# A change to a kernel

A Trainium2 kernel in raw Bass. Each change is traced through the code before it is run; then its result is given, and at the end why.

## The inputs

From the reference program:

~~~python
D_MODEL = 1024
BATCH = 1
SEQ = 512
DEPTH = 2
CHUNK = 64
Q_BLOCK = 128
ROPE_THETA = 10000.0
NORM_EPS = 1e-6
A_HEADS = 4
A_QK_DIM = 64
A_V_DIM = 2 * A_QK_DIM
B_HEADS = 8
B_Q_RANK = 256
B_KV_RANK = 128
B_NOPE_DIM = 64
B_ROPE_DIM = 32
B_V_DIM = 64
C_HEADS = 16
C_HEAD_DIM = 64
C_WIDTH = C_HEADS * C_HEAD_DIM
A_Q_COLS = A_HEADS * 2 * A_QK_DIM
A_V_COLS = A_HEADS * A_V_DIM
AB_IN_SPLITS = (A_Q_COLS, A_Q_COLS, A_V_COLS, B_Q_RANK, B_KV_RANK, B_ROPE_DIM)
AB_IN_DIM = sum(AB_IN_SPLITS)
AB_OUT_DIM = A_HEADS * A_V_DIM + B_HEADS * B_V_DIM
D_FF = ((8 * D_MODEL // 3 + 255) // 256) * 256
N_EVEN = (DEPTH + 1) // 2
N_ODD = DEPTH // 2
kernel_name = "hybrid_diff_mla_stickbreak_trunk"
_drawn_inputs = setup_inputs
def setup_inputs(seed: int = 0) -> dict:
    key = jax.random.key(seed)
    keys = list(jax.random.split(key, 32))
    def dense(shape, fan_in):
        return jax.random.normal(keys.pop(), shape, jnp.float32) * fan_in ** -0.5
    def gain(shape):
        return 1.0 + 0.02 * jax.random.normal(keys.pop(), shape, jnp.float32)
    return {
        "x": jax.random.normal(keys.pop(), (BATCH, SEQ, D_MODEL), jnp.float32),
        "norm_mix": gain((DEPTH, D_MODEL)),
        "norm_ffn": gain((DEPTH, D_MODEL)),
        "ab_w_in": dense((N_EVEN, D_MODEL, AB_IN_DIM), D_MODEL),
        "a_q_norm": gain((N_EVEN, A_QK_DIM)),
        "a_k_norm": gain((N_EVEN, A_QK_DIM)),
        "a_lambda": 0.1 * jax.random.normal(keys.pop(), (N_EVEN, 4, A_QK_DIM), jnp.float32),
        "a_out_norm": gain((N_EVEN, A_V_DIM)),
        "b_q_a_norm": gain((N_EVEN, B_Q_RANK)),
        "b_w_q_b": dense((N_EVEN, B_Q_RANK, B_HEADS * (B_NOPE_DIM + B_ROPE_DIM)), B_Q_RANK),
        "b_kv_a_norm": gain((N_EVEN, B_KV_RANK)),
        "b_w_kv_b": dense((N_EVEN, B_KV_RANK, B_HEADS * (B_NOPE_DIM + B_V_DIM)), B_KV_RANK),
        "b_q_nope_norm": gain((N_EVEN, B_NOPE_DIM)),
        "b_q_rope_norm": gain((N_EVEN, B_ROPE_DIM)),
        "b_k_nope_norm": gain((N_EVEN, B_NOPE_DIM)),
        "b_k_rope_norm": gain((N_EVEN, B_ROPE_DIM)),
        "ab_w_out": dense((N_EVEN, AB_OUT_DIM, D_MODEL), AB_OUT_DIM),
        "c_w_in": dense((N_ODD, D_MODEL, 3 * C_WIDTH), D_MODEL),
        "c_w_out": dense((N_ODD, C_WIDTH, D_MODEL), C_WIDTH),
        "ffn_w_gate": dense((DEPTH, D_MODEL, D_FF), D_MODEL),
        "ffn_w_up": dense((DEPTH, D_MODEL, D_FF), D_MODEL),
        "ffn_w_down": dense((DEPTH, D_FF, D_MODEL), D_FF),
    }
def setup_inputs(seed=0):
    import zlib
    import numpy as np
    out = dict(_drawn_inputs(seed))
    spreads = {}
    factors = {'norm_ffn': 3.15,
     'a_q_norm': 4.466,
     'a_k_norm': 5.018,
     'a_out_norm': 4.832,
     'b_q_a_norm': 8.0,
     'b_kv_a_norm': 8.0,
     'b_q_nope_norm': 8.0,
     'b_q_rope_norm': 8.0,
     'b_k_nope_norm': 8.0,
     'b_k_rope_norm': 8.0}
    for name, (base, spread) in spreads.items():
        noise = np.random.default_rng([zlib.crc32(name.encode()), seed]).standard_normal(out[name].shape)
        drawn = base * np.exp(spread * noise) if base else spread * noise
        out[name] = jnp.asarray(drawn.astype(out[name].dtype))
    for name, factor in factors.items():
        out[name] = (out[name] * factor).astype(out[name].dtype)
    return out
~~~

## The kernel

This version passes the check below. Parts that the changes do not touch are left out, as marked.

~~~python
import math
import numpy as np
import concourse.bass as bass
from concourse import mybir
F32 = mybir.dt.float32
F32R = mybir.dt.float32r
ALU = mybir.AluOpType
ACT = mybir.ActivationFunctionType
AX = mybir.AxisListType.X
P = 128
D = 1024
SEQ = 512
KT = D // P
# ... lines 14 to 23 left out
C_PAIRS = C_HEADS // 2
# ... lines 25 to 37 left out
FFN_HALF = 2 * HALF_F + KT
G_C = G_FFN0 + 2 * FFN_HALF
G_OUT1 = G_C + 3 * C_PAIRS
G_FFN1 = G_OUT1 + KT
# ... lines 42 to 45 left out
TO = [sum(TW[:b]) for b in range(NB)]
TWS = sum(TW)
# ... lines 48 to 80 left out
def width_of(g):
# ... lines 82 to 85 left out
    for first in (G_FFN0, G_FFN1):
        if first <= g < first + 2 * FFN_HALF and (g - first) % FFN_HALF >= 2 * HALF_F:
            return W_DOWN
    return W_IN
def trunk(nc, xt, w_ab, w_in, w_down, mats, masks_a, masks_c, tabs, rows, vecs, out):
    cursor = [nc.sbuf_base]
    def place(name, shape, dt, at=None):
        size = 4 * int(np.prod(shape[1:]))
        off = cursor[0] if at is None else at
        off = (off + 31) // 32 * 32
        t = nc.alloc_sbuf_tensor_at(name, list(shape), dt, offset=off)
        if at is None:
            cursor[0] = off + size
        return t, off + size
    def pair(name, shape, at=None):
        a, end = place(name + "_hi", shape, F32R, at)
        b, end = place(name + "_lo", shape, F32R, None if at is None else end)
# ... lines 103 to 105 left out
    (whi, wlo), _ = pair("w", [P, WSLOTS, W_DOWN])
# ... lines 107 to 120 left out
    vb0 = cursor[0]
# ... lines 122 to 136 left out
    assert vb0 == phase0 + 2 * half + 4 * B_HEADS * NB * (B_QK + B_NOPE)
    latn, end = place("latn", [P, NB, LAT], F32, at=phase0 + half // 2)
    assert end <= phase0 + half - 4 * 2 * NB * B_ROPE
    t2b, _ = place("t2b", [P, 2 * NB * B_ROPE], F32, at=phase0 + half - 4 * 2 * NB * B_ROPE)
    lat_sq, end = place("lat_sq", [P, NB, LAT], F32, at=phase0 + half)
    bk_sq, end = place("bk_sq", [P, 2, 4 * B_NOPE], F32, at=phase0 + half + half // 2)
    pj_sq, end = place("pj_sq", [P, SEQ], F32, at=phase0 + 2 * half - 4 * SEQ)
    bq_sq, end = place("bq_sq", [P, 2, 4 * B_QK], F32, at=phase0 + half // 2)
    rawt, end = place("rawt", [P, NB * 2 * (A_DIM + B_ROPE)], F32, at=q0)
    rawg, end = place("rawg", [P, 4 * (A_DIM + B_ROPE)], F32, at=end)
    rawm, end = place("rawm", [P, 2, 256], F32, at=end)
    assert end <= q0 + 4 * B_HEADS * NB * B_QK
    (qlhi, qllo), end = pair("ql", [P, 2, SEQ], at=pt0)
    (kvhi, kvlo), end = pair("kvl", [P, SEQ], at=end)
    assert end <= bq0
    krs, end = place("krs", [P, NB, B_ROPE], F32, at=r0)
    krpad, end = place("krpad", [P, NB, B_QK], F32, at=end)
    assert end <= r0 + 4 * SEQ
    qa, _ = place("qa", [P, 2, NB, 4 * A_DIM], F32, at=phase0)
    ka, _ = place("ka", [P, 2, NB, 4 * A_DIM], F32, at=phase0 + half)
    vsize = 4 * NB * 2 * P
    kb0 = q0 + 4 * B_HEADS * NB * B_QK
    vahi = [place(f"va{n}_hi", [P, NB, 2 * P], F32R, at=at)[0] for n, at in enumerate((q0, q0 + vsize))]
    valo = [place(f"va{n}_lo", [P, NB, 2 * P], F32R, at=at)[0] for n, at in enumerate((kb0, q0 + 2 * vsize))]
    (akhi, aklo), end = pair("ak", [P, SEQ], at=bq0)
    (aqhi, aqlo), end = pair("aq", [P, 2, SEQ], at=end)
    assert end <= bq0 + 4 * (4 * SEQ + 4 * NB * A_DIM + 4 * NB * B_ROPE)
# ... lines 164 to 170 stand in the diff
    end = phase0 + 64 + 2 * 4 * HALF_F * SEQ
    fy, end = place("fy", [P, SEQ], F32, at=end)
    fs, end = place("fs", [P, SEQ], F32, at=end)
    fu, end = place("fu", [P, SEQ], F32, at=end)
    fa, end = place("fa", [P, SEQ], F32, at=end)
    assert end <= vb0 + 512
    c0 = phase0 + 2 * 4 * KT * SEQ
    (cqhi, cqlo), end = pair("cq", [P, 2, SEQ], at=c0)
    ck, end = place("ck", [P, 2, SEQ], F32R, at=end)
    cv, end = place("cv", [P, NB, 2, P], F32R, at=end)
    cyq, end = place("cyq", [P, SEQ], F32, at=end)
    cyk, end = place("cyk", [P, SEQ], F32, at=end)
    cyv, end = place("cyv", [P, SEQ], F32, at=end)
    cmats, end = place("cmats", [P, 2, P], F32R, at=end)
    csmask, end = place("csmask", [P, 2, 256], F32R, at=end)
    (cz0, cz0lo), end = pair("cs0", [P, TWS], at=end)
    (cz1, cz1lo), end = pair("cs1", [P, TWS], at=end)
    cshi, cslo = (cz0, cz1), (cz0lo, cz1lo)
    ca0, end = place("ca0", [P, TWS], F32, at=end)
    ca1, end = place("ca1", [P, TWS], F32, at=end)
    ca = (ca0, ca1)
    cs, end = place("cs", [P, TWS], F32, at=end)
    co, _ = place("co", [P, SEQ], F32, at=end)
    assert end + 4 * SEQ <= nc.sbuf_usable_end, end
    crawm, end = place("crawm", [P, 768], F32, at=end - 4 * TWS)
    bank = [nc.alloc_psum_tensor(f"bank{i}", [P, SEQ], F32) for i in range(8)]
    sems = {}
    def S(name):
        if name not in sems:
            sems[name] = nc.alloc_semaphore(name)
        return sems[name]
# ... lines 202 to 209 left out
    def is_first(u):
        return isinstance(u, int) and u == 0
    def as3(ap, k):
        return ap if isinstance(k, int) else ap.rearrange("p (o n) -> p o n", o=1)
    def at_norm(n, what, value):
        return S("norm_" + what), value + n * {"sq": KT, "hi": KT, "lo": KT, "sum": KT - 1}.get(what, 1)
    def at_net(L, what, value):
        return S("net_" + what), value + L * 2 * (KT if what == "x" else HALF_F)
    def slot(g_static):
        return g_static % WSLOTS
    def load_chunk(sp, g, s, src, width):
        wait(sp, "w_lo", g - (WSLOTS - 1))
        sp.dma_start(wraw[:, s, 0:width], src).then_inc(S(f"w_in{s}"), 16)
    def split_hi(act, g, s, use, width=W_IN):
        act.wait_ge(S(f"w_in{s}"), 16 * use)
        wait(act, "chunk_done", g - (WSLOTS - 1))
        nc.scalar.activation(whi[:, s, 0:width], wraw[:, s, 0:width], ACT.Copy).then_inc(S("w_hi"), 1)
    def hi_static(act, g):
        if g < N_CHUNKS:
            split_hi(act, g, slot(g), g // WSLOTS + 1, width_of(g))
    def hi_at(act, g0, i, step):
        split_hi(act, g0 + i * step, slot(g0), g0 // WSLOTS + 1 + i * (step // WSLOTS))
    def split_lo(pool, g, s, width):
        pool.wait_ge(S("w_hi"), g + 1)
        nc.gpsimd.tensor_tensor(wlo[:, s, 0:width], wraw[:, s, 0:width], whi[:, s, 0:width],
                                ALU.subtract).then_inc(S("w_lo"), 1)
# ... lines 236 to 251 stand in the diff
        for kt in tiles:
            w = slice(kt * P, (kt + 1) * P)
            for n, (a, o) in enumerate(((whi, src_hi), (whi, src_lo), (wlo, src_hi))):
                last = nc.tensor.matmul(out_bank, a[:, slot(g), w], o[kt], start=(kt == 0 and n == 0),
                                        stop=(kt == len(src_hi) - 1 and n == 2))
        if kt == len(src_hi) - 1:
            last.then_inc(S("chunk_done"), 1)
    h_hi = [hhi[:, k, :] for k in range(KT)]
    h_lo = [hlo[:, k, :] for k in range(KT)]
    m_hi = [mhi[:, k, :] for k in range(KT)]
    m_lo = [mlo[:, k, :] for k in range(KT)]
    SUM = {n: i for i, n in enumerate(("x", "o0", "o1", "o2", "o3", "n1", "n2", "n3"))}
    ROOT = {n: i for i, n in enumerate(("lat", "b0", "b1", "q0", "k0", "k1", "q1", "o0", "o1", "o2", "o3", "n1", "n2",
                                        "n3"))}
    SPREAD = {n: i for i, n in enumerate(("o0", "o1", "o2", "o3", "n1", "n2", "n3"))}
    def rs_sum_pe(sources, cols, nh, b):
        for i in range(NB):
            for n, (src, rows) in enumerate(sources):
                last = nc.tensor.matmul(bank[b][:, i * nh:(i + 1) * nh], src[0:rows, i * P:(i + 1) * P],
                                        cols[0:rows, :], start=(n == 0), stop=(n == len(sources) - 1))
        last.then_inc(S("rs_sum"), 1)
    def rs_mean_dve(dve, name, scale, b):
        dve.wait_ge(S("rs_sum"), SUM[name] + 1)
        nc.vector.tensor_scalar(tiny[:, T_M:T_M + NB], bank[b][:, 0:NB], scale, EPS, ALU.mult,
                                ALU.add).then_inc(S("rs_mean"), 1)
    def rs_act(act, name, n):
        r = ROOT[name]
        m, y = tiny[:, T_M:T_M + n], tiny[:, T_Y:T_Y + n]
        act.wait_ge(S("rs_mean"), r + 1)
        nc.scalar.activation(y, m, ACT.Ln).then_inc(S("rs_ln"), 1)
        act.wait_ge(S("rs_ln"), r + 1)
        nc.scalar.activation(y, y, ACT.Exp, scale=-0.5).then_inc(S("rs_exp"), 1)
    def rs_newton_dve(dve, name, n, at):
        r = ROOT[name]
        m, y, a = (tiny[:, t:t + n] for t in (T_M, T_Y, T_A))
        dve.wait_ge(S("rs_exp"), r + 1)
        nc.vector.scalar_tensor_tensor(a, m, -0.5, y, ALU.mult, ALU.mult).then_inc(S("rs_step"), 1)
        dve.wait_ge(S("rs_step"), 2 * r + 1)
        nc.vector.tensor_tensor(a, a, y, ALU.mult).then_inc(S("rs_step"), 1)
        dve.wait_ge(S("rs_step"), 2 * r + 2)
        nc.vector.scalar_tensor_tensor(tiny[:, at:at + n], a, 1.5, y, ALU.add, ALU.mult).then_inc(S("rs_root"), 1)
    def rs_spread_pe(pe, name, b):
        pe.wait_ge(S("rs_root"), ROOT[name] + 1)
        for i in range(NB):
            z = tiny[:, Z_O + i:Z_O + i + 1]
            last = nc.tensor.matmul(bank[b][:, i * P:(i + 1) * P], z.broadcast_to([P, P]), M["ident"], start=True,
                                    stop=True)
        last.then_inc(S("rs_spread"), 1)
# ... lines 300 to 308 stand in the diff
                                       ALU.mult, ALU.subtract).then_inc(S("norm_lo"), 1)
    def norm_pool(pool, n, d):
        if d == 0:
            return
# ... lines 313 to 319 stand in the diff
            return
# ... lines 321 to 327 stand in the diff
        rs_sum_pe([(ssum, P)], M["ones"][:, 0:1], 1, b)
    def norm_rstd_dve(dve, n, b, meanwhile=None):
        rs_mean_dve(dve, f"n{n}", 1.0 / D, b)
        rs_newton_dve(dve, f"n{n}", NB, Z_O)
        if meanwhile is not None:
            meanwhile()
        dve.wait_ge(S("rs_spread"), SPREAD[f"n{n}"] + 1)
        nc.vector.tensor_copy(rstd[:], bank[b][:]).then_inc(S("norm_rstd"), 1)
        dve.wait_ge(S("norm_rstd"), n)
    def need_h(pe, n):
# ... lines 338 to 356 stand in the diff
            act.wait_ge(S("out_x"), L * KT + d + 1)
            norm_act(act, n, d)
            hi_static(act, g0 + d + 3)
# ... lines 360 to 371 stand in the diff
                body(i * 3 + j, j)
        for f in range(GU_LOOP, HALF_F):
            body(f, f % 3)
    def ffn_pe(pe, L, n):
        g_first = (G_FFN0, G_FFN1)[L]
        for s in range(2):
            g0 = g_first + s * FFN_HALF
            def gate_up(f, j):
                for c in range(2):
                    g = f * 2 + (g0 + c)
                    sl = slot(g0 + 2 * j + c)
                    if isinstance(f, int):
                        if s or f >= 3:
                            pe.wait_ge(*at_net(L, "yu"[c], s * HALF_F + f - 2 if f >= 3 else HALF_F))
                    elif s:
                        pe.wait_ge(*at_net(L, "yu"[c], f + (HALF_F - 2)))
                    project(pe, g, sl, bank[2 * j + c][:], h_hi, h_lo)
            if s == 0:
                for f in range(3):
                    for c in range(2):
# ... lines 392 to 402 stand in the diff
                            pe.wait_ge(*at_net(L, "yu"[c], i * 3 + (j - 2)))
                            project(pe, i * 6 + (g0 + 2 * j + c), slot(g0 + 2 * j + c),
                                    bank[2 * j + c][:], h_hi, h_lo)
                for f in range(GU_LOOP, HALF_F):
                    gate_up(f, f % 3)
            else:
                pe.wait_ge(*at_net(L, "x", 6))
                with pe.Fori(0, GU_LOOP // 3) as i:
                    for j in range(3):
                        for c in range(2):
                            pe.wait_ge(*at_net(L, "yu"[c], i * 3 + (j - 2 + HALF_F)))
                            project(pe, i * 6 + (g0 + 2 * j + c), slot(g0 + 2 * j + c),
                                    bank[2 * j + c][:], h_hi, h_lo)
                for f in range(GU_LOOP, HALF_F):
                    gate_up(f, f % 3)
            gd = g0 + 2 * HALF_F
            f_hi = [f_of[L][0][:, k, :] for k in range(HALF_F)]
            f_lo = [f_of[L][1][:, k, :] for k in range(HALF_F)]
            def need_f(kt):
                pe.wait_ge(*at_net(L, "lo", s * HALF_F + kt + 1))
            down_banks = (6, 7, 0)
            for d in range(3):
                if s:
                    pe.wait_ge(*at_net(L, "x", KT))
                project(pe, gd + d, slot(gd + d), bank[down_banks[d]][:], f_hi, f_lo,
                        need_f if d == 0 else None)
            for d in range(3, KT):
                pe.wait_ge(*at_net(L, "x", s * KT + d - 2))
                project(pe, gd + d, slot(gd + d), bank[down_banks[d % 3]][:], f_hi, f_lo)
    def ffn_act(act, L, n_next):
        g_first = (G_FFN0, G_FFN1)[L]
        for s in range(2):
            g0 = g_first + s * FFN_HALF
            def tile(i, j):
                f = i * 3 + j
                def split_ahead(c):
# ... lines 439 to 447 stand in the diff
            with act.Fori(0, GU_LOOP // 3) as i:
                for j in range(3):
                    tile(i, j)
            for f in range(GU_LOOP, HALF_F):
                tile(GU_LOOP // 3, f - GU_LOOP)
            for d in range(KT):
                act.wait_ge(*at_net(L, "x", s * KT + d + 1))
                if s and n_next is not None:
                    norm_act(act, n_next, d)
                hi_static(act, g0 + 2 * HALF_F + d + 3)
    def ffn_dve(dve, L, n, n_next):
        g_first = (G_FFN0, G_FFN1)[L]
        norm_rstd_dve(dve, n, 7)
        for s in range(2):
            g0 = g_first + s * FFN_HALF
            def tile(f, j):
                dve.wait_ge(S("chunk_done"), f * 2 + (g0 + 1))
                nc.vector.tensor_tensor(fy[:], bank[2 * j][:], rstd[:], ALU.mult).then_inc(S("net_y"), 1)
                dve.wait_ge(S("chunk_done"), f * 2 + (g0 + 2))
                nc.vector.tensor_tensor(fu[:], bank[2 * j + 1][:], rstd[:], ALU.mult).then_inc(S("net_u"), 1)
                dve.wait_ge(*at_net(L, "u", f + (s * HALF_F + 1)))
                dve.wait_ge(*at_net(L, "s", f + (s * HALF_F + 1)))
                nc.vector.tensor_tensor(fa[:], fu[:], fs[:], ALU.mult).then_inc(S("net_a"), 1)
                dve.wait_ge(*at_net(L, "hi", f + (s * HALF_F + 1)))
                nc.vector.tensor_tensor(tile_at(f_of[L][1], f), as3(fa[:], f), tile_at(f_of[L][0], f),
                                        ALU.subtract).then_inc(S("net_lo"), 1)
            ffn_each(dve, tile)
            gd = g0 + 2 * HALF_F
            for d in range(KT):
                dve.wait_ge(S("chunk_done"), gd + d + 1)
                if s:
                    dve.wait_ge(*at_net(L, "x", KT))
                b = bank[(6, 7, 0)[d % 3]]
                nc.vector.tensor_tensor(x[:, d, :], b[:], x[:, d, :], ALU.add).then_inc(S("net_x"), 1)
                if s and n_next is not None:
# ... lines 483 to 497 left out
    def lat_pe(pe):
        for kt in range(KT):
            g, k = kt // 2, kt % 2
            c = slice(k * LAT, (k + 1) * LAT)
            pe.wait_ge(*at_norm(0, "lo", kt + 1))
            if k == 0:
                pe.wait_ge(S("w_hi"), g + 1)
            if kt < KT - 1:
                for i in range(NB):
                    nc.tensor.matmul(bank[i][:, 0:LAT], tok(hhi, kt, i), whi[:, slot(g), c], start=(kt == 0), stop=False)
                    nc.tensor.matmul(bank[i][:, 0:LAT], tok(hlo, kt, i), whi[:, slot(g), c], start=False, stop=False)
                if k == 0:
                    pe.wait_ge(S("w_lo"), g + 1)
                for i in range(NB):
                    last = nc.tensor.matmul(bank[i][:, 0:LAT], tok(hhi, kt, i), wlo[:, slot(g), c], start=False,
# ... lines 513 to 515 left out
            else:
                for i in range(NB):
                    nc.tensor.matmul(bank[i][:, 0:LAT], tok(hhi, kt, i), whi[:, slot(g), c], start=False, stop=False)
                    nc.tensor.matmul(bank[i][:, 0:LAT], tok(hlo, kt, i), whi[:, slot(g), c], start=False, stop=False)
                    nc.tensor.matmul(bank[i][:, 0:LAT], tok(hhi, kt, i), wlo[:, slot(g), c], start=False,
                                     stop=True).then_inc(S("lat" if i < NB - 1 else "chunk_done"), 1)
    def lat_sq_act(act, i):
        act.wait_ge(*at_lat(i))
        nc.scalar.activation(lat_sq[:, i, :], bank[i][:, 0:LAT], ACT.Square).then_inc(S("l_sq"), 1)
# ... lines 525 to 555 left out
    def lat_trans_pe(pe):
        for k in range(3):
            if k == 0:
                pe.wait_ge(S("l_q"), NB)
            elif k == 2:
# ... lines 561 to 612 left out
    def bq_pe(pe, hf, i):
# ... lines 614 to 620 left out
        for k in range(2):
# ... lines 622 to 624 left out
            last = nc.tensor.matmul(o, tok(qlhi, k, i), wlo[:, slot(g), c], start=False, stop=(k == 1))
        last.then_inc(S("bq" if i < NB - 1 else "chunk_done"), 1)
    def bkv_pe(pe, hf, i):
# ... lines 628 to 636 left out
        nc.tensor.matmul(o, kvhi[:, c], wlo[:, slot(g), 0:BKV_N], start=False,
                         stop=True).then_inc(S("bkv" if i < NB - 1 else "chunk_done"), 1)
    def bq_act(act, hf, i):
# ... lines 640 to 648 left out
        nc.scalar.activation(bq_sq[:, i % 2, :], bank[i % 2][:, 0:BQ_N], ACT.Square).then_inc(S("bq_sq"), 1)
# ... lines 650 to 654 left out
    def bkv_act(act, hf, i):
# ... lines 656 to 661 left out
        nc.scalar.activation(bk_sq[:, i % 2, :], bank[KV_BANK[n % 3]][:, 0:256], ACT.Square).then_inc(S("bk_sq"), 1)
# ... lines 663 to 705 left out
        for t, at in ((qb, 0), (kb, 16)):
# ... lines 707 to 714 left out
    def pj_pe(pe, p, c, i):
# ... lines 716 to 724 left out
        for k in range(4):
# ... lines 726 to 730 left out
            last = nc.tensor.matmul(o, tok(hhi, 4 * c + k, i), wlo[:, slot(g), w], start=False,
# ... lines 732 to 734 left out
        elif c == 1 and i == 1:
            last.then_inc(S("pj"), 1)
    def qk_act(act, p, t):
# ... lines 738 to 740 left out
        nc.scalar.activation(pj_sq[:], bank[PJ[t]][:], ACT.Square).then_inc(S("pj_sq"), 1)
# ... lines 742 to 800 left out
        at, lo, hi = PT_AT[c]
# ... lines 802 to 1007 left out
    def a_qk_act(act, u):
# ... lines 1009 to 1012 left out
        act.wait_ge(*at_a("kt", u + 1))
# ... lines 1014 to 1026 left out
    def a_osq_act(act, u):
        act.wait_ge(*at_a("o", u + 1))
        nc.scalar.activation(osq[:], bank[OUT][:], ACT.Square).then_inc(S("a_osq"), 1)
# ... lines 1030 to 1042 left out
    def a_ospread_pe(pe, u):
        if u < A_HEADS - 1:
            pe.wait_ge(*at_a("qlo", 2 * u + 4))
        rs_spread_pe(pe, f"o{u}", TRQ)
# ... lines 1047 to 1056 left out
    def out_step_pe(g, e, b, k, first, start, stop):
        w = slice((4 * e + k) * P, (4 * e + k + 1) * P)
        nc.tensor.matmul(b, whi[:, slot(g), w], mhi[:, first + k, :], start=start, stop=False)
        nc.tensor.matmul(b, whi[:, slot(g), w], mlo[:, first + k, :], start=False, stop=False)
        return nc.tensor.matmul(b, wlo[:, slot(g), w], mhi[:, first + k, :], start=False, stop=stop)
# ... lines 1062 to 1080 left out
    def oa_pe(pe, d, tiles):
        g, e, b = G_OA + d // 2, d % 2, bank[OA_BANK[d % 4]][:]
        if tiles[0] == 0:
            pe.wait_ge(S("w_lo"), g + 1)
            if d >= 4:
                pe.wait_ge(S("out_x"), d - 3)
            elif d == 0:
                pe.wait_ge(*at_a("mlo", A_HEADS - 1))
            elif d == 1:
                pe.wait_ge(S("ob_x"), KT)
            elif d == 3:
                pe.wait_ge(S("a_og"), A_HEADS)
        if tiles[-1] == A_HEADS - 1:
            pe.wait_ge(*at_a("mlo", A_HEADS))
        for k in tiles:
            last = out_step_pe(g, e, b, k, 0, k == 0, k == A_HEADS - 1)
        if tiles[-1] == A_HEADS - 1:
            last.then_inc(S("chunk_done" if e else "oa"), 1)
    def oa_dve(dve, d):
        if d % 2:
            dve.wait_ge(S("chunk_done"), G_OA + d // 2 + 1)
        else:
            dve.wait_ge(S("oa"), d // 2 + 1)
        nc.vector.tensor_tensor(x[:, d, :], bank[OA_BANK[d % 4]][:], x[:, d, :], ALU.add).then_inc(S("out_x"), 1)
        if d:
            norm_dve(dve, 1, d - 1)
        if d == KT - 1:
            norm_dve(dve, 1, d)
    def oa_act(act, d):
        act.wait_ge(S("out_x"), d + 1)
        norm_act(act, 1, d)
        if d % 2:
            hi_static(act, G_OA + 3 + d // 2)
    ZB = ((0, 1, 2), (3, 4, 5))
    CP, CO = 6, 7
    ZAT = ((0, 0), (1, 0), (2, 0), (2, 256))
# ... lines 1117 to 1123 stand in the diff
            if t == "q":
                pe.wait_ge(S("c_vy"), u)
            else:
                pe.wait_ge(S("c_qy" if t == "k" else "c_ky"), u + 1)
        project(pe, u * 3 + (G_C + c), slot(G_C + c), c_proj_bank(u, c)[:], h_hi, h_lo, n)
    def c_scores_pe(pe, u, j):
        if j == 0:
            pe.wait_ge(S("c_qhi"), u * 4 + 4)
            pe.wait_ge(S("c_qlo"), u * 2 + 2)
            pe.wait_ge(S("c_klo"), u * 2 + 2)
        for kb in range(NB):
            b, o = ZAT[kb]
            z = bank[ZB[j][b]][:, o:o + TW[kb]]
            for n, c in enumerate((cqhi, cqlo)):
                nc.tensor.matmul(z, ck[:, j, kb * P:(kb + 1) * P], c[:, j, TQ[kb]:SEQ],
                                 start=(n == 0 and kb < 3), stop=False, skip_group_check=True)
            last = nc.tensor.matmul(z[:, 0:256], ident_r[:], csmask[:, 1 if kb == 3 else 0, :], start=False,
                                    stop=True, skip_group_check=True)
            if kb != 2:
                last.then_inc(S(f"c_z{j}"), 1)
    def c_chain_act(act, u, j, b):
        z, a = bank[ZB[j][b]][:, 0:BW[b]], ca[j][:, BO[b]:BO[b] + BW[b]]
        n = u * 3 + (b + 1)
# ... lines 1147 to 1152 left out
    def c_chain_dve(dve, u, j, b):
        z = bank[ZB[j][b]][:, 0:BW[b]]
# ... lines 1155 to 1162 left out
    def c_tail_pe(pe, u, j):
        pe.wait_ge(S(f"c_slo{j}"), u * 3 + 3)
        for kb in range(NB):
            b, o = ZAT[kb]
            for src in range(kb, NB):
                w = TW[src]
                z = bank[ZB[j][b]][:, o + TW[kb] - w:o + TW[kb]]
# ... lines 1170 to 1174 left out
    def c_w_act(act, u, j, b):
        act.wait_ge(S(f"c_tail{j}"), u * 3 + (b + 1))
        z = bank[ZB[j][b]][:, 0:BW[b]]
        nc.scalar.activation(z, z, ACT.Exp).then_inc(S(f"c_w{j}"), 1)
    def c_w_dve(dve, u, j, b):
        w = bank[ZB[j][b]][:, 0:BW[b]]
        r = slice(BO[b], BO[b] + BW[b])
        n = u * 3 + (b + 1)
        dve.wait_ge(S(f"c_w{j}"), n)
        if b == 0:
            dve.wait_ge(S(f"c_tail{j}"), u * 3 + 3)
        nc.vector.tensor_copy(cshi[j][:, r], w).then_inc(S(f"c_whi{j}"), 1)
        dve.wait_ge(S(f"c_whi{j}"), n)
        nc.vector.tensor_tensor(cslo[j][:, r], w, cshi[j][:, r], ALU.subtract).then_inc(S(f"c_wlo{j}"), 1)
# ... lines 1189 to 1201 left out
    def c_y_dve(dve, u, t):
        c = "qkv".index(t)
        dve.wait_ge(S("chunk_done"), u * 3 + (G_C + c + 1))
        y = (cyq, cyk, cyv)[c]
        if t == "q":
            nc.vector.scalar_tensor_tensor(y[:], c_proj_bank(u, c)[:], C_DIM ** -0.5, rstd[:], ALU.mult,
                                           ALU.mult).then_inc(S("c_qy"), 1)
        else:
            nc.vector.tensor_tensor(y[:], c_proj_bank(u, c)[:], rstd[:], ALU.mult).then_inc(S(f"c_{t}y"), 1)
    def c_slot_act(act, u, t):
        act.wait_ge(S(f"c_{t}y"), u + 1)
        for j in range(2):
            r = slice(C_DIM * j, C_DIM * (j + 1))
            if t == "k":
                nc.scalar.activation(ck[0:C_DIM, j, :], cyk[r, :], ACT.Copy).then_inc(S("c_khi"), 1)
            else:
                for half in range(2):
                    nc.scalar.activation(cqhi[C_DIM * half:C_DIM * (half + 1), j, :], cyq[r, :],
                                         ACT.Copy).then_inc(S("c_qhi"), 1)
# ... lines 1221 to 1231 left out
    def c_vt_pe(pe, u):
        pe.wait_ge(S("c_vy"), u + 1)
        if not is_first(u):
# ... lines 1235 to 1249 left out
    with nc.Block() as block:
        @block.sync
        def _(sp):
# ... lines 1253 to 1263 left out
            def run(g0, n, src, first, width):
                loops = n // WSLOTS
                if loops > 1:
                    with sp.Fori(0, loops) as i:
                        for j in range(WSLOTS):
                            load_chunk(sp, i * WSLOTS + (g0 + j), slot(g0 + j),
                                       src[bass.ds(i * WSLOTS + (first + j), 1), :, :].rearrange("o p n -> p (o n)"),
# ... lines 1271 to 1273 left out
                for k in range(loops * WSLOTS, n):
                    load_chunk(sp, g0 + k, slot(g0 + k), src[first + k, :, 0:width], width)
# ... lines 1276 to 1287 left out
            run(G_OUT1, KT, w_in, row, W_IN)
# ... lines 1289 to 1299 left out
        def _(pool):
            def run(g0, n, width):
                loops = n // WSLOTS
                if loops > 1:
                    with pool.Fori(0, loops) as i:
                        for j in range(WSLOTS):
                            split_lo(pool, i * WSLOTS + (g0 + j), slot(g0 + j), width)
                else:
                    loops = 0
                for k in range(loops * WSLOTS, n):
                    split_lo(pool, g0 + k, slot(g0 + k), width)
# ... lines 1311 to 1332 left out
            for u in range(B_HEADS):
# ... lines 1334 to 1338 left out
                elif u in (2, 4):
                    qk_add_pool(pool, 1 + u // 2)
                elif u in (3, 5):
# ... lines 1342 to 1349 left out
            for L, g_first in ((0, G_FFN0), (1, G_FFN1)):
# ... lines 1351 to 1355 left out
                for d in range(KT):
                    if L == 0:
# ... lines 1358 to 1360 left out
                if L == 0:
                    run(G_C + 3, 3 * C_PAIRS - 3, W_IN)
                    run(G_OUT1, 3, W_IN)
                    for d in range(KT):
                        norm_pool(pool, 3, d)
                        split_lo(pool, G_OUT1 + d + 3, slot(G_OUT1 + d + 3), width_of(G_OUT1 + d + 3))
        @block.scalar
        def _(act):
# ... lines 1369 to 1457 left out
                    a_qk_act(act, u + 1)
                for c in range(3):
                    a_pt_act(act, u, c)
            hi_static(act, 26)
            a_osq_act(act, A_HEADS - 1)
            rs_act(act, f"o{A_HEADS - 1}", NB)
            a_mhi_act(act, A_HEADS - 1)
            for d in range(KT):
                oa_act(act, d)
            rs_act(act, "n1", NB)
            ffn_act(act, 0, 2)
            act.preload_act_table_set("natural_log_exp_and_others")
            rs_act(act, "n2", NB)
            def c_act(u, nxt, hi):
                if u is not None:
                    for b in range(3):
                        c_chain_act(act, u, 0, b)
                    if not is_first(u):
                        c_lower_act(u - 1, 1)
                    c_chain_act(act, u, 1, 0)
                    if not is_first(u):
                        cout_act(u - 1, 1)
                    c_chain_act(act, u, 1, 1)
# ... lines 1481 to 1501 stand in the diff
                    hi(2)
                if nxt is None:
                    c_lower_act(u, 1)
                    cout_act(u, 1)
            def c_lower_act(u, j):
                act.wait_ge(S("c_o"), u * 2 + (j + 1))
                nc.scalar.activation(co[C_DIM * j:C_DIM * (j + 1), :], bank[CO][C_DIM:P, :],
                                     ACT.Copy).then_inc(S("c_lower"), 1)
            def cout_act(u, j):
                act.wait_ge(S("c_out"), u * 2 + (j + 1))
                r = slice(C_DIM * j, C_DIM * (j + 1))
                nc.scalar.activation(tile_at(mhi, u, r), as3(co[r, :], u), ACT.Copy).then_inc(S("c_mhi"), 1)
            c_act(None, 0, lambda c: hi_static(act, G_C + 3 + c))
            c_act(0, 1, lambda c: hi_static(act, G_C + 6 + c))
            with act.Fori(1, C_PAIRS - 1) as i:
                c_act(i, i + 1, lambda c: hi_at(act, G_C + 6 + c, i, 3))
            c_act(C_PAIRS - 1, None, None)
            out_act(act, G_OUT1, 1, 3)
            rs_act(act, "n3", NB)
            ffn_act(act, 1, None)
        @block.vector
        def _(dve):
# ... lines 1524 to 1578 left out
            for u in range(B_HEADS):
# ... lines 1580 to 1602 left out
                elif u in (3, 5):
                    rs_newton_dve(dve, ("k0", "k1")[u // 4], 16, Z_K + 16 * (u // 4))
                elif u == 6:
# ... lines 1606 to 1652 left out
            norm_rstd_dve(dve, 2, CO, c_prepare)
            def c_out(u, j):
                dve.wait_ge(S("c_lower"), u * 2 + (j + 1))
                r = slice(C_DIM * j, C_DIM * (j + 1))
                nc.vector.tensor_tensor(co[r, :], bank[CO][0:C_DIM, :], co[r, :], ALU.add).then_inc(S("c_out"), 1)
            def c_out_lo(u, j):
                dve.wait_ge(S("c_mhi"), u * 2 + (j + 1))
                r = slice(C_DIM * j, C_DIM * (j + 1))
                nc.vector.tensor_tensor(tile_at(mlo, u, r), as3(co[r, :], u), tile_at(mhi, u, r),
                                        ALU.subtract).then_inc(S("c_mlo"), 1)
                dve.wait_ge(S("c_mlo"), u * 2 + (j + 1))
            def c_dve(u, nxt):
                if u is not None:
                    for b in range(3):
                        c_chain_dve(dve, u, 0, b)
                    if not is_first(u):
                        c_out(u - 1, 1)
                    c_chain_dve(dve, u, 1, 0)
                if nxt is not None:
                    c_y_dve(dve, nxt, "q")
                if u is not None:
                    if not is_first(u):
                        c_out_lo(u - 1, 1)
# ... lines 1676 to 1693 stand in the diff
                if u is not None:
                    c_out_lo(u, 0)
                if nxt is None:
                    c_out(u, 1)
                    c_out_lo(u, 1)
            c_dve(None, 0)
            c_dve(0, 1)
            with dve.Fori(1, C_PAIRS - 1) as i:
                c_dve(i, i + 1)
            c_dve(C_PAIRS - 1, None)
            out_dve(dve, G_OUT1, 1, 3)
            ffn_dve(dve, 1, 3, None)
        @block.tensor
        def _(pe):
            def keep_busy(n):
                for _ in range(n):
                    nc.tensor.matmul(bank[7][:], zeros[:, 0:P], zeros[:, 0:SEQ], start=True, stop=True)
            pe.wait_ge(S("zeros"), 1)
            keep_busy(10)
            lat_pe(pe)
            pe.wait_ge(S("mat_in"), 16)
            pe.wait_ge(S("lam_prod"), 2)
            nc.tensor.matmul(bank[5][:, 0:2], M["ones"], tiny[:, T_LP:T_LP + 2], start=True,
                             stop=True).then_inc(S("lam_sum"), 1)
            norm_pe(pe, 0, 4)
# ... lines 1719 to 1757 left out
                a_scores_pe(pe, u, 2)
                a_scores_pe(pe, u, 3)
                if u:
                    a_ospread_pe(pe, u - 1)
                ob_pe(pe, u, 0)
                if u < A_HEADS - 1:
                    a_qk_pe(pe, u + 1)
                a_ptrans_pe(pe, u)
                ob_pe(pe, u, 1)
                for kb in range(NB):
                    a_values_pe(pe, u, kb)
            u = A_HEADS - 1
            oa_pe(pe, 0, range(u))
            a_osum_pe(pe, u)
            oa_pe(pe, 1, range(u))
            a_ospread_pe(pe, u)
            oa_pe(pe, 2, range(u))
            oa_pe(pe, 3, range(u))
            for d in range(4):
                oa_pe(pe, d, (u,))
            for d in range(4, KT):
                oa_pe(pe, d, range(A_HEADS))
            ffn_pe(pe, 0, 1)
# ... lines 1781 to 1786 stand in the diff
                if nxt is not None:
                    c_proj_pe(pe, nxt, "q", need_h(pe, 2) if u is None else None)
                if u is not None:
                    if nxt is None:
                        pe.wait_ge(S("c_vy"), C_PAIRS)
                        out_early_pe(pe, G_OUT1, 1, 0, range(KT - 2))
                    c_tail_pe(pe, u, 0)
                    c_vt_pe(pe, u)
                else:
                    norm_pe(pe, 2, CO)
                if nxt is not None:
                    c_proj_pe(pe, nxt, "k")
                if u is None:
                    rs_spread_pe(pe, "n2", CO)
                if u is not None:
                    c_tail_pe(pe, u, 1)
                    c_values_pe(pe, u, 0)
                    if nxt is None:
                        pe.wait_ge(S("c_mlo"), C_HEADS - 2)
                        out_early_pe(pe, G_OUT1, 1, 1, range(KT - 1))
                if nxt is not None:
                    c_proj_pe(pe, nxt, "v")
                if u is not None:
# ... lines 1810 to 1817 stand in the diff
            c_pe(C_PAIRS - 1, None)
            out_pe(pe, G_OUT1, 1, (S("c_mlo"), C_HEADS))
            ffn_pe(pe, 1, 3)
def constants():
    f = np.float32
    i = np.arange(P)
    mats = np.stack([np.eye(P, dtype=f), np.ones((P, P), f)], axis=1)
    hidden = np.where(i[:, None] // CHUNK < i[None, :] // CHUNK, f(BIG), f(0))
    masks_a = np.zeros((P, 2, 256), f)
    masks_a[:, 0, :P], masks_a[:, 0, P:], masks_a[:, 1, P:] = hidden, BIG, hidden
    later = np.where(i[None, :] <= i[:, None], f(BIG), f(0))
    masks_c = np.zeros((P, 768), f)
    masks_c[:, 0:P] = -(i[:, None] >= i[None, :]).astype(f)
    masks_c[:, P:2 * P] = -1.0
    masks_c[:, 256:384] = later
    masks_c[:, 512:640] = BIG
    masks_c[:, 640:768] = later
    def table(half):
        freq = np.power(f(THETA), -np.arange(half, dtype=f) / f(half)).astype(f)
        ang = (np.arange(SEQ, dtype=f)[:, None] * freq[None, :]).astype(f)
        c, s = np.cos(ang), np.sin(ang)
        t = np.concatenate([c, c, -s, s], axis=1).astype(f)
        return t.reshape(NB, P, 4 * half).transpose(1, 0, 2).reshape(P, -1)
    tabs = np.concatenate([table(A_DIM // 2), table(B_ROPE // 2)], axis=1)
    return mats, masks_a, masks_c, tabs
def layout(i):
    f = np.float32
    a = {k: np.asarray(t) for k, t in i.items()}
    def chunks(w, tiles=None):
# ... lines 1847 to 1864 left out
    def out_half(first):
        t = wo[:, :, first:first + W_IN // 2]
# ... lines 1867 to 1885 left out
    grow = sum([gain_row(a[n][0]) for n in ("a_q_norm", "a_k_norm", "b_q_rope_norm", "b_k_rope_norm")], [])
# ... lines 1887 to 1912 left out
~~~

## The check

Each version is built for the chip and then run in the instruction-level simulator with its race detector on. The run must end, and the outputs must be finite and agree with the reference within bounds. A version can fail by a data race, a semaphore race, a deadlock, NaN or inf, wrong values, a read of memory that it has not written, or a refusal by the build. The simulator fills memory that was never written with NaN and refuses most reads of bytes that still belong to an earlier tile. The race detector takes semaphore waits and drains, with what follows from them, as order. Queue order serves between TensorE's matmuls and transposes, except in the row-tile case below; on another engine it does not order a compute instruction's write after an earlier compute instruction's read, whatever the distance. It also counts as data races, when nothing orders them, two engines on one PSUM bank and 32-partition quadrant, reads included; two matmuls from different row tiles of one tiling mode into one bank and quadrant; and two Pool instructions in which different Q7 cores both read or both write the same 16 partitions, the cores being counted from each operand's start partition. A wait on an engine's compute instruction covers its earlier compute instructions. Most reads of SBUF or PSUM bytes last written under another tensor's name are refused, padding included.

## Change 1, to the kernel above

~~~diff
--- before.py
+++ after.py
@@ -164,7 +164,7 @@
     e1, end = place("e1", [P, TWS], F32, at=h0)
     on, end = place("on", [P, SEQ], F32, at=end)
     osq, end = place("osq", [P, SEQ], F32, at=end)
-    sqn, end = place("sqn", [P, 2, SEQ], F32, at=vb0 + 512)
+    sqn, end = place("sqn", [P, 4, SEQ], F32, at=vb0 + 512)
     ssum, _ = place("ssum", [P, SEQ], F32, at=end)
     zeros = ptlo
     f_of = (pair("f0", [P, HALF_F, SEQ], at=phase0)[0], pair("f1", [P, HALF_F, SEQ], at=phase0 + 64)[0])
@@ -236,16 +236,25 @@
     def project(pe, g, s, out_bank, src_hi, src_lo, first=None):
         n = len(src_hi)
         pe.wait_ge(S("w_hi"), g + 1)
-        for kt in range(n):
-            if first is not None:
-                first(kt)
+        def high(kt):
             w = whi[:, s, kt * P:(kt + 1) * P]
             nc.tensor.matmul(out_bank, w, src_hi[kt], start=(kt == 0), stop=False)
             nc.tensor.matmul(out_bank, w, src_lo[kt], start=False, stop=False)
+        def low(kt):
+            return nc.tensor.matmul(out_bank, wlo[:, s, kt * P:(kt + 1) * P], src_hi[kt], start=False,
+                                    stop=(kt == n - 1))
+        early = n if first is None else n - 1
+        for kt in range(early):
+            if first is not None:
+                first(kt)
+            high(kt)
         pe.wait_ge(S("w_lo"), g + 1)
-        for kt in range(n):
-            last = nc.tensor.matmul(out_bank, wlo[:, s, kt * P:(kt + 1) * P], src_hi[kt],
-                                    start=False, stop=(kt == n - 1))
+        for kt in range(early):
+            last = low(kt)
+        if first is not None:
+            first(n - 1)
+            high(n - 1)
+            last = low(n - 1)
         last.then_inc(S("chunk_done"), 1)
     def project_tiles(pe, g, out_bank, src_hi, src_lo, tiles):
         pe.wait_ge(S("w_lo"), g + 1)
@@ -300,9 +309,9 @@
     def norm_act(act, n, d):
         nc.scalar.activation(hhi[:, d, :], x[:, d, :], ACT.Copy,
                              scale=v(V_GAIN + KT * n + d)).then_inc(S("norm_hi"), 1)
-        if d >= 2:
-            act.wait_ge(*at_norm(n, "sum", max(1, d - 2)))
-        nc.scalar.activation(sqn[:, d % 2, :], x[:, d, :], ACT.Square).then_inc(S("norm_sq"), 1)
+        if d >= 4:
+            act.wait_ge(*at_norm(n, "sum", max(1, d - 4)))
+        nc.scalar.activation(sqn[:, d % 4, :], x[:, d, :], ACT.Square).then_inc(S("norm_sq"), 1)
     def norm_dve(dve, n, d):
         dve.wait_ge(*at_norm(n, "hi", d + 1))
         nc.vector.scalar_tensor_tensor(hlo[:, d, :], x[:, d, :], v(V_GAIN + KT * n + d), hhi[:, d, :],
@@ -313,7 +322,7 @@
         pool.wait_ge(*at_norm(n, "sq", d + 1))
         if d > 1:
             pool.wait_ge(*at_norm(n, "sum", d - 1))
-        nc.gpsimd.tensor_tensor(ssum[:], sqn[:, 0, :] if d == 1 else ssum[:], sqn[:, d % 2, :],
+        nc.gpsimd.tensor_tensor(ssum[:], sqn[:, 0, :] if d == 1 else ssum[:], sqn[:, d % 4, :],
                                 ALU.add).then_inc(S("norm_sum"), 1)
     def norm_sum_dve(dve, n, d):
         if d == 0:
@@ -321,7 +330,7 @@
         dve.wait_ge(*at_norm(n, "sq", d + 1))
         if d > 1:
             dve.wait_ge(*at_norm(n, "sum", d - 1))
-        nc.vector.tensor_tensor(ssum[:], sqn[:, 0, :] if d == 1 else ssum[:], sqn[:, d % 2, :],
+        nc.vector.tensor_tensor(ssum[:], sqn[:, 0, :] if d == 1 else ssum[:], sqn[:, d % 4, :],
                                 ALU.add).then_inc(S("norm_sum"), 1)
     def norm_pe(pe, n, b):
         pe.wait_ge(*at_norm(n, "sum", KT - 1))
@@ -338,19 +347,21 @@
         def first(kt):
             pe.wait_ge(*at_norm(n, "lo", kt + 1))
         return first
-    OUT_BANK = (6, 2)
-    OUT_EARLY = 2
+    OUT_BANK = (6, 2, 0, 1, 6, 7, 6, 7)
+    OUT_EARLY = 3
+    def out_bank(d):
+        return bank[OUT_BANK[d]][:]
     def out_early_pe(pe, g0, L, d, tiles):
-        project_tiles(pe, g0 + d, bank[OUT_BANK[d % 2]][:], m_hi, m_lo, tiles)
+        project_tiles(pe, g0 + d, out_bank(d), m_hi, m_lo, tiles)
     def out_pe(pe, g0, L, heads_done):
         pe.wait_ge(*heads_done)
         for d in range(KT):
-            b = bank[OUT_BANK[d % 2]][:]
+            b = out_bank(d)
             if d < OUT_EARLY:
                 project_tiles(pe, g0 + d, b, m_hi, m_lo, (KT - 1,))
                 continue
-            if d >= 2:
-                pe.wait_ge(S("out_x"), L * KT + d - 1)
+            if d in (4, 6, 7):
+                pe.wait_ge(S("out_x"), L * KT + (1 if d == 4 else d - 1))
             project(pe, g0 + d, slot(g0 + d), b, m_hi, m_lo)
     def out_act(act, g0, L, n):
         for d in range(KT):
@@ -360,12 +371,13 @@
     def out_dve(dve, g0, L, n):
         for d in range(KT):
             dve.wait_ge(S("chunk_done"), g0 + d + 1)
-            nc.vector.tensor_tensor(x[:, d, :], bank[OUT_BANK[d % 2]][:], x[:, d, :],
+            nc.vector.tensor_tensor(x[:, d, :], out_bank(d), x[:, d, :],
                                     ALU.add).then_inc(S("out_x"), 1)
             if d:
                 norm_dve(dve, n, d - 1)
         norm_dve(dve, n, KT - 1)
     GU_LOOP = HALF_F // 3 * 3
+    SUM_AFTER = (1, 0)
     def ffn_each(eng, body):
         with eng.Fori(0, GU_LOOP // 3) as i:
             for j in range(3):
@@ -392,11 +404,10 @@
                         g = g0 + 2 * f + c
                         project(pe, g, slot(g), bank[2 * f + c][:], h_hi, h_lo,
                                 need_h(pe, n) if f == 0 and c == 0 else None)
-                        if f == 0:
-                            if c == 0:
-                                norm_pe(pe, n, 7)
-                            else:
-                                rs_spread_pe(pe, f"n{n}", 7)
+                        if 2 * f + c == SUM_AFTER[L]:
+                            norm_pe(pe, n, 7)
+                        elif 2 * f + c == SUM_AFTER[L] + 1:
+                            rs_spread_pe(pe, f"n{n}", 7)
                 with pe.Fori(1, GU_LOOP // 3) as i:
                     for j in range(3):
                         for c in range(2):
@@ -439,9 +450,9 @@
                     g = g0 + 2 * j + c
                     split_hi(act, i * 6 + g, slot(g), i * 2 + (g // WSLOTS + 1),
                              width_of(i * 6 + g) if isinstance(i, int) else W_IN)
+                split_ahead(3)
                 act.wait_ge(*at_net(L, "y", f + (s * HALF_F + 1)))
                 nc.scalar.activation(fs[:], fy[:], ACT.Silu).then_inc(S("net_s"), 1)
-                split_ahead(3)
                 act.wait_ge(*at_net(L, "a", f + (s * HALF_F + 1)))
                 nc.scalar.activation(tile_at(f_of[L][0], f), as3(fa[:], f), ACT.Copy).then_inc(S("net_hi"), 1)
                 split_ahead(4)
@@ -1117,7 +1128,7 @@
     BW = (512, 384, 512)
     BO = (0, 512, 896)
     def c_proj_bank(u, c):
-        return bank[(CP, *ZB[0])[c]] if is_first(u) else bank[CP]
+        return bank[(CP, ZB[0][0], ZB[1][0])[c]] if is_first(u) else bank[CP]
     def c_proj_pe(pe, u, t, n=None):
         c = "qkv".index(t)
         if not (is_first(u)):
@@ -1481,21 +1492,24 @@
                     c_chain_act(act, u, 1, 2)
                 if nxt is not None:
                     c_slot_act(act, nxt, "q")
+                    if u is None:
+                        c_slot_act(act, nxt, "k")
                     hi(0)
                 if u is not None:
                     c_w_act(act, u, 0, 0)
                     c_v_act(act, u)
                     for b in range(1, 3):
                         c_w_act(act, u, 0, b)
-                if nxt is not None:
+                    for b in range(2):
+                        c_w_act(act, u, 1, b)
+                if nxt is not None and u is not None:
                     c_slot_act(act, nxt, "k")
                 if u is not None:
                     c_lower_act(u, 0)
+                    c_w_act(act, u, 1, 2)
                 if nxt is not None:
                     hi(1)
                 if u is not None:
-                    for b in range(3):
-                        c_w_act(act, u, 1, b)
                     cout_act(u, 0)
                 if nxt is not None:
                     act.wait_ge(S("c_vy"), nxt + 1)
@@ -1676,18 +1690,23 @@
                     c_chain_dve(dve, u, 1, 1)
                     c_chain_dve(dve, u, 1, 2)
                 if nxt is not None:
+                    if u is None:
+                        c_y_dve(dve, nxt, "k")
                     c_slot_dve(dve, nxt, "q")
                 if u is not None:
                     c_w_dve(dve, u, 0, 0)
                     c_v_dve(dve, u)
                     for b in range(1, 3):
                         c_w_dve(dve, u, 0, b)
+                if nxt is not None and u is not None:
+                    c_y_dve(dve, nxt, "k")
+                if u is not None:
+                    c_w_dve(dve, u, 1, 0)
                 if nxt is not None:
-                    c_y_dve(dve, nxt, "k")
                     c_slot_dve(dve, nxt, "k")
                 if u is not None:
                     c_out(u, 0)
-                    for b in range(3):
+                    for b in range(1, 3):
                         c_w_dve(dve, u, 1, b)
                 if nxt is not None:
                     c_y_dve(dve, nxt, "v")
@@ -1781,6 +1800,8 @@
             def c_pe(u, nxt):
                 if u is not None:
                     c_scores_pe(pe, u, 0)
+                    if is_first(u):
+                        pe.wait_ge(S("c_vy"), 1)
                     c_scores_pe(pe, u, 1)
                 if u is None:
                     pe.wait_ge(*at_net(0, "x", KT + 7))
@@ -1810,8 +1831,8 @@
                     c_values_pe(pe, u, 1)
                 if nxt is None:
                     out_early_pe(pe, G_OUT1, 1, 0, (KT - 2,))
+                    out_early_pe(pe, G_OUT1, 1, 2, range(KT - 1))
             c_pe(None, 0)
-            pe.wait_ge(S("c_vy"), 1)
             c_pe(0, 1)
             with pe.Fori(1, C_PAIRS - 1) as i:
                 c_pe(i, i + 1)
~~~

### Trace

1. Hunks in order.
- `sqn` grows from 2 to 4 slots at `vb0 + 512`; `ssum` behind it moves by 4096 bytes.
- `project` splits into `high`/`low`; with `first`, the last tile is done after the `w_lo` wait.
- `norm_act`, `norm_pool` and `norm_sum_dve` index `d % 4`, with the wait from d = 4.
- `OUT_BANK` becomes (6,2,0,1,6,7,6,7), `OUT_EARLY` 3, with new `out_x` waits.
- `SUM_AFTER` = (1, 0) sets the chunk after which `norm_pe` runs, with `rs_spread_pe` one chunk later; both stay in bank 7.
- `split_ahead(3)` moves before the Silu wait.
- `c_proj_bank(0, v)` moves from bank 1 to bank 3; the `c_vy` wait moves between the two score calls.
- `c_act` and `c_dve` reorder `c_w`, `c_y k` and `c_slot k`.
- A third early output chunk goes to bank 0.

2. Does the larger `sqn` land on live bytes? HALF_F = 11, KT = 8. Reading half as 16384 puts vb0 at phase0+53248, consistent with the `fa` assert: 64 + 45056 + 8192 = 53312 <= 53760. `sqn` is then 53760..61952 and `ssum` 61952..64000. In the C layout, c0 = 32768, cyv is 53248..55296, cmats ends at 56320, csmask at 58368, and cs0_hi is 58368..64000 (TWS 1408). Slots 2 and 3 and `ssum` now lie on cs0_hi.

3. Norm 2 uses `sqn` before C. `c_prepare` runs as `meanwhile`, after `rs_newton_dve`, whose chain goes rs_exp, rs_mean, rs_sum, `norm_pe`, norm_sum 7. All slot reads and the `ssum` read have finished by then. cyv and cs0 are written later still.

4. Norm 3 writes `sqn` over cs0_hi. `out_act` waits on out_x, which follows chunk_done of G_OUT1, given by a PE matmul after every `c_values_pe`. The cs0_hi readers are therefore done. What surrounds vb0 in the A/B phases is in left-out lines. As visible, the bytes are those of B's values: norm 0 finishes them before the PE goes past `norm_pe(pe, 0, 4)`, and norm 1 starts after the PE's `oa` increment.

5. Slot reuse. The sum at d = 1 reads slots 0 and 1; the sum at d reads slot d % 4 and raises the count to d. d=4 writes slot 0 and waits sum 1; d=5, slot 1, sum 1; d=6, slot 2, sum 2; d=7, slot 3, sum 3. Each matches its reader. d=2 and 3 have no wait, but the earlier norm's reads of slots 2 and 3 precede its rs_sum, which ACT has since followed through rs_mean.

6. `project` with `first`. Start is at kt=0 high and stop at low(7), the last matmul issued; all twenty-four products remain. Could waiting on `w_lo` before `first(n-1)` close a cycle? The PE increments nothing between these waits in either order, so the set needed before chunk_done is unchanged. `low(kt)` for kt < n-1 reads tiles already waited for. The name `out_bank` is a parameter inside `project` and `project_tiles`, so the new function does not collide.

7. Output banks. d0 uses 6, d1 2, d2 0, d3 1, d4 6, d5 7, d6 6, d7 7. d4 waits out_x 9, so d0 is drained. d6 waits 13, so d4 is drained; d7 waits 14, so d5 is drained. d5 takes bank 7 (CO) unwaited: `heads_done` is c_mlo 16, and `c_out_lo(7,1)` follows c_mhi, c_out and c_lower, the last readers of CO. d3 in bank 1 is covered by the same wait, since DVE read that bank earlier.

8. Early chunk d2 in bank 0, `range(KT - 1)`. Bank 0's last reader is `c_w_dve(7,0,0)`. `c_values_pe(7,0)`, printed earlier on the PE, consumes cs0_lo; its wait is left out, but the DVE must also have passed it for `c_values` j=1 and CO. Tiles 0..6 need pair 6: c_mlo 14 was waited before d1's early part. Weights: the ACT loop at i=6 splits G_C+24..26 = G_OUT1+0..2, and Pool does `run(G_OUT1, 3, W_IN)`. WSLOTS is left out; `step // WSLOTS` with step 3 fits three slots, so three open chunks fill them, and G_OUT1+3 waits for d0 only. Banks 6, 2 and 0 hold one open group each, which suits the Trainium skill's PSUM page, where a first matmul clears the bits of its own bank.

9. Can the output stage stall? Pool's `norm_pool(3,2)`, ahead of the split for d5, needs sq 3, then out_x 11, then d2's chunk. d2 finishes without d5. `norm_act` d=4 needs sum 1, long available. No cycle appears.

10. FFN1 entering bank 0. `first(0)` waits only `norm_dve(3,0)`, which DVE issues before its read of bank 0 at d=2: is that a race? No: `out_pe` at d=7 has already waited out_x 14, covering d0..d5, thus banks 0, 1 and 2. Bank 7: `norm_pe(3,7)` follows the first project, whose `first(7)` waits `norm_dve(3,7)`, after d7's add.

11. FFN0, SUM_AFTER 1. `norm_pe` follows chunk 1 and the spread follows chunk 2. Chunks 0..2 were split by `oa_act` before `rs_act n1`, so the PE reaches the sum without ACT's tiles. DVE's rstd waits for the spread, then reads chunk 0 in bank 0. Pool's order there is partly left out; no need of the sum is visible in its splits.

12. `split_ahead(3)` at tile f: chunk g0+2f+3 waits chunk g0+2f, which the `y` wait needed too. PE does not wait on tile f's Silu to finish chunk g0+2f, so the split's wait on that chunk can be met ahead of the Silu. At f=10 it is down chunk 1, waiting chunk 20 of the half.

13. C start. q goes to bank 6, k to 0, v to 3. `c_scores_pe(0,0)` writes banks 0..2 and waits c_klo, made from cyk after DVE read bank 0. Bank 3's v is read by `c_y_dve v`; `pe.wait_ge(S("c_vy"), 1)` stands before the j=1 scores on banks 3..5. This closes. For the loop variable `is_first` is false, and c_vy 1 has long passed.

14. Start order: DVE does y q, y k, slot q; ACT does slot q, slot k, hi(0). k's weights were split at the end of FFN0, so hi(0) after slot k starves nothing. `u is not None` guards keep each k step at one per pair.

15. Middle trip, u=3, nxt=4. DVE: w(0,0..2), y k, w(1,0), slot k, out(3,0), w(1,1..2), y v. ACT: w(0,..), w(1,0..1), slot k, lower(3,0), w(1,2). PE: q, tail 0, vt, k, tail 1, values 0, v, values 1. DVE's y k needs k, which needs only c_qy. ACT's w(1,0) needs tail 1, after k. ACT's slot k needs y k, already ahead of DVE's w(1,0). ACT's lower needs values 0, which needs DVE's w(0,..). DVE's out needs lower, and w(1,2) follows on both. No cycle.

16. Hazards of the move: y k overwrites cyk, last read by slot k of pair u; scores(u) waited c_klo, and k's chunk_done comes after them on the PE. ck is rewritten after that same chunk, so its readers are done. The cs1 rewrite still waits all three tails in `c_w_dve` b=0. At u=7 the nxt blocks drop out cleanly.

17. Weighing: every traced buffer, bank and count closes. The riskiest access is FFN1's first matmul into bank 0 after d2, closed by `pe.wait_ge(S("out_x"), L * KT + (1 if d == 4 else d - 1))` at d=7. Left-out lines around vb0 and `c_values_pe` keep some doubt. The forecast is a pass.

Verdict before the run: it passes the check (chance of passing: 85 in 100).

### Result

The version passed the check. It also gave the right result on a Trainium2 chip.

## Why change 1 passed

A near version failed with a data race:

~~~text
PsumBankConflict: PSUM bank conflict (core 0): PE WRITE(bank0) and the earlier DVE READ(bank0) both use PSUM bank 0, partitions 0-31, and nothing orders them: the earlier instruction is DVE instruction #920 and engine PE is only synchronized with DVE instructions through #918.
Prior Instruction I-4082 : DVE TensorTensor wait:S[chunk_done]>=119 out=[dt.float32@x_49_set+3072:[[4096, 128], [1, 512]]] in=[dt.float32@bank0_set:[[512, 128], [1, 512]], dt.float32@x_49_set+3072:[[4096, 128], [1, 512]]] op=AluOpType.add  update:S[out_x]++1
[cut]
~~~

From that version to this one:

~~~diff
--- before.py
+++ after.py
@@ -348,8 +348,8 @@
             pe.wait_ge(*at_norm(n, "lo", kt + 1))
         return first
-    OUT_BANK = (6, 2, 0, 1)
+    OUT_BANK = (6, 2, 0, 1, 6, 7, 6, 7)
     OUT_EARLY = 3
     def out_bank(d):
-        return bank[OUT_BANK[d % 4]][:]
+        return bank[OUT_BANK[d]][:]
     def out_early_pe(pe, g0, L, d, tiles):
         project_tiles(pe, g0 + d, out_bank(d), m_hi, m_lo, tiles)
@@ -361,6 +361,6 @@
                 project_tiles(pe, g0 + d, b, m_hi, m_lo, (KT - 1,))
                 continue
-            if d >= 4:
-                pe.wait_ge(S("out_x"), L * KT + d - 3)
+            if d in (4, 6, 7):
+                pe.wait_ge(S("out_x"), L * KT + (1 if d == 4 else d - 1))
             project(pe, g0 + d, slot(g0 + d), b, m_hi, m_lo)
     def out_act(act, g0, L, n):
~~~

The easiest place to break is the hand-over from the last output projection to FFN1, whose first `project` writes `bank[2 * f + c][:]`, bank 0. Its `first(0)` asks only for `norm_lo` of tile 0, so that wait covers none of the late adds.

In the near version `OUT_BANK[d % 4]` over (6, 2, 0, 1) put d = 6 in bank 0. The message shows that add: x offset 3072 is 6 × 512, it waits for chunk_done 119, and it is DVE instruction #920. PE was ordered only through #918. Likely that is the add of d = 5: the `w_hi` wait on FFN1's first chunk leads to ACT's split, issued behind `act.wait_ge(S("out_x"), L * KT + d + 1)` at d = 5. The message does not print the writing matmul; FFN1's first `project` is the likely one.

Now the table (6, 2, 0, 1, 6, 7, 6, 7) leaves d = 2 as bank 0's last user in this stage. Its add is the third, and d = 7 waits for `out_x` 14, so it is ordered before FFN1. The changed waits make the reuse safe: d = 4 waits 9, d = 6 waits 13, d = 7 waits 14.

The deciding rule, from the message and the PSUM page, is that two engines on one bank and quadrant need an order.

The trace in hindsight. The forecast was right. Steps 7 and 10 decided it: the bank table with its waits, and FFN1's entry into bank 0.

False details:
- Step 2, "Slots 2 and 3 and `ssum` now lie on cs0_hi": slot 2 is 57856..59904, so its first 512 bytes lie on csmask, which ends at 58368. The matmuls reading csmask are also finished by norm 3.
- Step 6, "all twenty-four products remain": with `need_f`, n is 11, giving 33, and the last is low(10).
- Step 15, "which needs only c_qy": `project` also waits for `w_hi` and `w_lo`.

Steps 4, 8, 11 and 15 leaned on left-out lines, and step 2 assumed half = 16384. The pass settles those doubts for this check; the chip result was also right.

To carry over. When a change rotates PSUM banks through a stage, check the next stage's first write to each bank against the last read of that bank, and count which add the PE's waits really reach.
